# A change to a kernel

A Trainium2 kernel in raw Bass. Each change is traced through the code before it is run; then its result is given, and at the end why.

## The inputs

From the reference program:

~~~python
D_MODEL = 1024
BATCH = 1
SEQ = 256
DEPTH = 2
HEAD_DIM = 64
MOBA_HEADS = D_MODEL // (2 * HEAD_DIM)
MOBA_BLOCK = 256
MOBA_TOPK = 3
NSA_HEADS = D_MODEL // (2 * HEAD_DIM)
NSA_KV_GROUPS = 2
NSA_HEADS_PER_GROUP = NSA_HEADS // NSA_KV_GROUPS
NSA_CMP_BLOCK = 32
NSA_CMP_STRIDE = 16
NSA_CMP_HIDDEN = 256
NSA_SLC_BLOCK = 64
NSA_TOPN = 16
NSA_WINDOW = 512
NSA_FORCE_SCORE = 1e6
FOX_HEADS = D_MODEL // HEAD_DIM
D_FF = 4 * D_MODEL
REL_BUCKETS = 32
REL_MAX_DISTANCE = 1024
QUERY_BLOCK = 128
SEQ_ALIGN = MOBA_BLOCK
RMS_EPS = 1e-5
NEG_INF = -1e30
MOBA_W = MOBA_HEADS * HEAD_DIM
NSA_W = NSA_HEADS * HEAD_DIM
NSA_KV_W = NSA_KV_GROUPS * HEAD_DIM
EVEN_SPLITS = (MOBA_W, MOBA_W, MOBA_W, NSA_W) + (NSA_KV_W,) * 6 + (3 * NSA_HEADS,)
EVEN_IN = sum(EVEN_SPLITS)
FOX_W = FOX_HEADS * HEAD_DIM
ODD_SPLITS = (FOX_W, FOX_W, FOX_W, FOX_HEADS)
ODD_IN = sum(ODD_SPLITS)
N_BIAS_HEADS = MOBA_HEADS + NSA_HEADS
DEPTH_2 = 1
D_MIX = D_MODEL
D_POOL = D_MIX // 2
Q_BLOCK = 128
def setup_inputs(seed=0):
    out = dict(first_inputs(seed))
    for name, value in second_inputs(seed + 1).items():
        if name != "x":
            out[name + "_2"] = value
    return out
def setup_inputs(seed=0):
    import zlib
    import numpy as np
    out = dict(_drawn_inputs(seed))
    spreads = {}
    factors = {'mix_norm': 5.207,
     'cmp_pos_k': 8.0,
     'final_norm': 2.842,
     'b_ada_2': 2.908,
     'g_ffn1_2': 7.293,
     'g_mix_2': 4.866,
     'pool_scale_2': 6.509,
     'g_ffn2_2': 7.564}
    for name, (base, spread) in spreads.items():
        noise = np.random.default_rng([zlib.crc32(name.encode()), seed]).standard_normal(out[name].shape)
        drawn = base * np.exp(spread * noise) if base else spread * noise
        out[name] = jnp.asarray(drawn.astype(out[name].dtype))
    for name, factor in factors.items():
        out[name] = (out[name] * factor).astype(out[name].dtype)
    return out
~~~

## The kernel

This version passes the check below. Parts that the changes do not touch are left out, as marked.

~~~python
# ... lines 1 to 4 stand in the diff
F32 = mybir.dt.float32
F32R = mybir.dt.float32r
ALU = mybir.AluOpType
ACT = mybir.ActivationFunctionType
AX_X = mybir.AxisListType.X
P = 128
T = 256
TT = T // P
D = 1024
KT = D // P
HD = 64
HEADS = 8
# ... lines 17 to 20 left out
N_CMP = 15
V1W = 792
BIG = 1e30
SW = 384
REL = 2 * P + T - 1
# ... lines 26 to 35 left out
ADA_PIECE = 512
ADA_W = 9 * D
COLS = {}
N_COLS = 0
for _name, _n in [("cmp_w2", 256), ("mix0", 8), ("mlp0", 8), ("mix1", 8), ("mlp1", 8), ("gf1", 8), ("gmix", 8), ("gf2", 8),
                  ("pool_scale", 4), ("pos", 32), ("c", 8), ("row_ok", 2),
                  ("w_pool", 512), ("w_forget", 128), ("ident", 128)]:
    COLS[_name] = N_COLS
    N_COLS += _n
PAIR = 3 * HD
NSA_V = 4 * PAIR
# ... lines 47 to 53 stand in the diff
        base = [-(-nc.sbuf_base // 64) * 64]
        def place(name, shape, dt=F32, at=None):
            size = -(-int(np.prod(shape[1:])) * 4 // 64) * 64
            if at is None:
                at = base[0]
                base[0] += size
            t = nc.alloc_sbuf_tensor_at(name, list(shape), dt, offset=at)
            return t
        def sem(name):
            return ctx.enter_context(nc.semaphore(name))
        raw = place("raw", [P, RING, UNIT])
# ... lines 65 to 87 left out
        acc_ada = place("acc_ada", [P, ADA_W])
# ... lines 89 to 92 left out
        fmask = place("fmask", [P, T])
        par_at = base[0]
        par = place("par", [P, N_COLS])
        cmp_bias = place("cmp_bias", [P, 16, 16], at=fmask_at)
        kc = place("kc", [P, 2, 2, 16], F32R)
        vcmp = place("vcmp", [16, 2, HD], at=V_at + 4 * VW["even"] * 4)
# ... lines 99 to 104 left out
        inv_gates = place("inv_gates", [P, TT, 24])
        gates_e = place("gates_e", [P, TT, 24], at=probT_lo_at + 512)
        stat = place("stat", [P, 16, 2])
        modc = place("modc", [P, 9 * KT])
        gainc = place("gainc", [P, 3 * KT])
        silu_c = place("silu_c", [P, KT])
        wf_hi = place("wf_hi", [P, KT, 16], F32R, at=probT_lo_at)
        wf_lo = place("wf_lo", [P, KT, 16], F32R, at=probT_lo_at + KT * 16 * 4)
        fz = place("fz", [16, 4, T], at=tok_at)
        cum = place("cum", [16, T], at=tok_at + 4 * T * 4)
        cum_r = place("cum_r", [112, T], F32R, at=par_at + COLS["cmp_w2"] * 4)
        pick_r = place("pick_r", [112, 2, 16], F32R, at=gates_at)
# ... lines 117 to 128 stand in the diff
        prob = work[:, 2 * SW:6 * SW].rearrange("p (b c) -> p b c", b=4)
        hid_act = work[:, 0:1536].rearrange("p (b c) -> p b c", b=3)
        hid_f = work[:, 1536:2048]
        shifted = work[:, 0:1024].rearrange("p (b c) -> p b c", b=2)
        pair = work[:, 0:1024].rearrange("p (v g t) -> p v g t", v=2, g=2)
        blk = work[:, 1024:1984].rearrange("p (v j n) -> p v j n", v=2, j=16)
        hid30 = place("hid30", [30, 2, 256], at=qkv_at + (8 + 6) * 2 * T * 4)
        pcT = [place(f"pcT{c}", [16, 2, T], at=at_) for c, at_ in enumerate((
            qkv_at + (8 + 6) * 2 * T * 4, qkv_at + (8 + 7) * 2 * T * 4, qkv_at + (16 * 2 + 6) * T * 4,
            V_at + 4 * VW["even"] * 4 + 2 * HD * 4))]
        assert 4 * VW["even"] + 2 * HD + 2 * T <= 3 * TT * D
        pc = cmp_bias
        def pc_(name, n, k=0):
            return par[:, COLS[name] + k:COLS[name] + k + n]
        ident = pc_("ident", P)
        cw2 = pc_("cmp_w2", 256).rearrange("p (v t d) -> p v t d", v=2, t=2)
# ... lines 145 to 155 stand in the diff
        probsT_hi = sem("probsT_hi")
        raw_landed = [sem(f"raw_landed{i}") for i in range(RING)]
        hi_ready = sem("hi_ready")
        lo_ready = sem("lo_ready")
        unit_used = sem("unit_used")
        feat_taken = sem("feat_taken")
        values_taken = sem("values_taken")
        hid_ready = sem("hid_ready")
        h_ready = sem("h_ready")
        sumsq = sem("sumsq")
        mean_ready = sem("mean_ready")
        root_ready = sem("root_ready")
        sums_done = sem("sums_done")
        rows_scaled = sem("rows_scaled")
        bank_turned = sem("bank_turned")
        act_high = sem("act_high")
        act_split = sem("act_split")
        dve_step = sem("dve_step")
        act_step = sem("act_step")
        pool_step = sem("pool_step")
        rel_rows = sem("rel_rows")
# ... lines 177 to 184 stand in the diff
        hidc_ready = sem("hidc_ready")
        ckv_done = sem("ckv_done")
        ckv_taken = sem("ckv_taken")
        cscores = sem("cscores")
        cshifted = sem("cshifted")
        cprobs = sem("cprobs")
        cscaled = sem("cscaled")
        cprobsT = sem("cprobsT")
        cprobsT_sb = sem("cprobsT_sb")
        gates_exp = sem("gates_exp")
        scores_done = sem("scores_done")
# ... lines 196 to 212 left out
        mod_done = sem("mod_done")
        mod_taken = sem("mod_taken")
        gate_done = sem("gate_done")
        gate_taken = sem("gate_taken")
        gain_ready = sem("gain_ready")
        dil_landed = sem("dil_landed")
        row_landed = sem("row_landed")
        pooled_done = sem("pooled_done")
        pooled_taken = sem("pooled_taken")
        out_ready = sem("out_ready")
        out_stored = sem("out_stored")
# ... lines 224 to 229 stand in the diff
            at = (part * TT + t) * VW[kind] + c0
            return bass.AP(V_all, at, [list(V_all[:, 0:1].ap[0])] + [list(c) for c in counts])
        def value_moves(kind):
            moves = []
            for t in range(TT):
                if kind != "dil":
                    moves.append((t, 2 * t, 512, 0, [[PAIR, 4], [2 * HD, 2], [1, HD]], "p (a b c) -> p a b c", dict(b=2, c=HD)))
                if kind == "even":
                    moves.append((t, 2 * t + 1, 256, NSA_V + HD, [[2 * HD, 4], [1, HD]], "p (a c) -> p a c", dict(c=HD)))
                else:
                    moves.append((t, 2 * t + 1, 512, 0 if kind == "dil" else 4 * PAIR, [[PAIR, 4], [2 * HD, 2], [1, HD]],
# ... lines 241 to 256 stand in the diff
        SCALE_LAG, TURN_LAG, ROUND_LAG, PV_LAG = 1, 3, 4, 5
        TURN = {n: 4 * i for i, n in enumerate(
            ["mix0", "even_out", "mlp0", "mix1", "fox_out", "mlp1", "gf1", "gmix", "dil_out", "gf2"])}
        BANK = {"mix0": 0, "mlp0": 4, "mix1": 8, "mlp1": 12, "gf1": 16, "gmix": 20, "pooled": 24, "gf2": 26}
        NORM = {n: 2 * i for i, n in enumerate(
            ["mix0", "mlp0", "mix1", "mlp1", "final", "gf1", "gmix", "gf2", "last"])}
        EPS = {n: (1e-5 if n in ("mix0", "mlp0", "mix1", "mlp1", "final") else 1e-6) for n in NORM}
        SUMS = {n: 3 * i for i, n in enumerate(["out_even", "mlp0", "out_fox", "mlp1", "glu0", "out_dil", "glu1"])}
        feat_before = {}
        n = 0
        for name, k in (("qk_moba", 4), ("q_nsa", 4), ("mlp0", FF1), ("qk_fox", 8), ("mlp1", FF1),
# ... lines 268 to 272 left out
        V_PHASE = {"even": "v_even", "fox": "v_fox", "dil": "uv_dil"}
        V_BEFORE = {"even": 0, "fox": 4, "dil": 8}
# ... lines 275 to 277 left out
        def _(sp):
            for t in range(TT):
                sp.dma_start(h[:, t, :], x[t * P:(t + 1) * P, :]).then_inc(x_landed[t], 16)
            sp.dma_start(par[:, :], cols[:, :]).then_inc(par_landed, 16)
            for u in range(RING):
                sp.dma_start(raw[:, u, :], stream[u]).then_inc(raw_landed[u], 16)
            with sp.Fori(1, N_UNITS // RING) as i:
                for s in range(RING):
                    sp.wait_ge(lo_ready, i * RING + (s - RING + 1))
                    sp.dma_start(raw[:, s, :], stream[i * RING + s]).then_inc(raw_landed[s], 16)
            for u in range(N_UNITS - N_UNITS % RING, N_UNITS):
                sp.wait_ge(lo_ready, u - RING + 1)
                sp.dma_start(raw[:, u % RING, :], stream[u]).then_inc(raw_landed[u % RING], 16)
            for t in range(TT):
                sp.wait_ge(out_ready, t + 1)
                sp.dma_start(out[t * P:(t + 1) * P, :], tok[:, t, :]).then_inc(out_stored, 16)
            sp.wait_ge(out_stored, 16 * TT)
        @block.gpsimd
        def _(pool):
            pool.memset(ones[:, :], 1.0).then_inc(pool_step, 1)
            pool.wait_ge(pool_step, 1)
# ... lines 299 to 308 stand in the diff
            n_ada = ADA_W // ADA_PIECE * KT
            for nb in range(ADA_W // ADA_PIECE):
                c0 = ADA_W - ADA_PIECE * (nb + 1)
                if c0 == 4 * D - ADA_PIECE:
                    pool.wait_ge(logits_ready, EVEN[1])
                    pool.memset(acc_ada[:, 0:4 * D], 0.0).then_inc(pool_step, 1)
                    pool.wait_ge(pool_step, 4)
                    pool.dma_start(acc_ada[0:1, 0:4 * D], b_ada[:, 0:4 * D]).then_inc(bada_landed, 16)
                    pool.wait_ge(bada_landed, 32)
                for k in range(KT):
                    v = KT * nb + k
# ... lines 320 to 324 left out
                    acc = acc_ada[:, c0:c0 + ADA_PIECE]
                    pool.tensor_tensor(acc, acc, part, ALU.add).then_inc(ada_step, 1)
                    pool.wait_ge(ada_step, 2 * v + 2)
                    if v + 2 < n_ada:
                        pool.dma_start(ada_raw[:, s, :], ada[v + 2]).then_inc(ada_landed[s], 16)
        @block.scalar
        def _(act):
            steps = [0]
            def chain(ins):
                steps[0] += 1
                ins.then_inc(act_step, 1)
                act.wait_ge(act_step, steps[0])
# ... lines 337 to 363 left out
            def turn(name, gain, shift=None):
                n, m = BANK[name], TURN[name]
                for c in range(4):
# ... lines 367 to 369 left out
                    for k in range(2):
                        kt = 2 * c + k
                        src = ps[4 + c][:, k * T:(k + 1) * T]
                        if shift is None:
                            ins = nc.scalar.activation(a_hi[:, kt, :], src, ACT.Identity,
                                                       scale=gain[:, kt:kt + 1])
                        else:
                            ins = nc.scalar.activation(shifted[:, c % 2, k * T:(k + 1) * T], src, ACT.Identity,
                                                       bias=shift[:, kt:kt + 1], scale=gain[:, kt:kt + 1])
                    ins.then_inc(act_high, 1)
            def outputs(n_heads, pooled=False):
                act.wait_ge(pv_done, n_heads)
                for c in range(4):
                    src = pooled_y[:, c, :] if pooled and c < 2 else ps[c][:, :]
                    nc.scalar.activation(a_hi[:, 2 * c:2 * c + 2, :], src, ACT.Copy).then_inc(act_high, 1)
            def stack(j, tile, scale, keys):
                for b in range(2):
                    src = ps[4 + j % 4][64 * b:64 * b + 64, :].rearrange("p (a b) -> p a b", a=2)
                    two = k_two if keys else q_two
                    for half in ((b, 1 - b) if keys else (b,)):
                        ins = nc.scalar.activation(two[64 * half:64 * half + 64, tile:tile + 2, b, :], src, ACT.Copy, scale=scale)
# ... lines 391 to 399 left out
            def values(kind):
                last = FIRST[V_PHASE[kind]] + 4
                advance(last + 2)
                for t, bank, w, c0, counts, form, sizes in value_moves(kind):
                    act.wait_ge(unit_used, last)
                    nc.scalar.activation(v_cols(kind, 0, t, c0, counts), ps[bank][:, 0:w].rearrange(form, **sizes),
                                         ACT.Copy).then_inc(val_hi, 1)
            def take_gate(j, banks):
                v = 3 * j + ADA_GATE
                for n in range(2):
                    act.wait_ge(gate_done, 2 * j + n + 1)
                    nc.scalar.activation(acc_ada[:, v * D + 512 * n:v * D + 512 * n + 512], ps[banks[n]][:, :],
                                         ACT.Copy, scale=(1.0 if j == 1 else 0.5)).then_inc(gate_taken, 1)
            def soft(first, last, between=None):
                for i in range(first, last + ROUND_LAG):
# ... lines 415 to 420 left out
                    if i < last:
# ... lines 422 to 425 left out
                        for t, lo, hi in ((1, 0, 256), (0, 256, 384)):
                            kk = k + 8 * t
                            ins = nc.scalar.activation(prob[:, i % 4, lo:hi], logit[:, i % 2, lo:hi], ACT.Exp, scale=-1.0,
                                                       bias=low[:, kk:kk + 1], accum_out=den[:, kk:kk + 1])
# ... lines 430 to 447 left out
            def glu(name):
# ... lines 449 to 467 left out
                        if i is None:
                            advance(a + k + 1)
                        else:
                            round_in_loop(i, 6, a + k)
                n_loop = (FF2 - 1) // 2 - (1 if last else 0)
                with act.Fori(0, n_loop) as i:
                    block_(i, 0)
                    block_(i, 1)
                sent[0] = u0 + 2 + 6 * n_loop + 2
                if last:
                    block_(None, 2 * n_loop)
# ... lines 479 to 501 stand in the diff
                act.wait_ge(unit_used, u0 + j + 1)
                stack(j, 4 + 2 * (j % 2), -0.125 if j < 2 else 1.0, j == 2)
            advance(u0 + 3 + RING)
            act.wait_ge(unit_used, u0 + 4)
            for v in range(2):
                for g in range(2):
                    src = ps[7][64 * g:64 * g + 64, v * T:(v + 1) * T]
                    nc.scalar.activation(pair[0:64, v, g, :], src, ACT.Copy)
                    ins = nc.scalar.activation(pair[64:128, v, g, 0:T - 1], src[:, 1:T], ACT.Copy)
            ins.then_inc(feat_taken, 1)
# ... lines 512 to 539 left out
            act.dma_start(fmask[:, :], fox_mask).then_inc(mask_landed, 16)
# ... lines 541 to 548 left out
            def forget():
                act.wait_ge(fz_taken, 1)
                chain(nc.scalar.activation(fz[:, 2, :], fz[:, 1, :], ACT.Exp))
                nc.scalar.activation(fz[:, 3, :], fz[:, 2, :], ACT.Ln, bias=1.0).then_inc(fz_exp, 1)
# ... lines 553 to 567 left out
            act.dma_start(dil_b, dil_bias).then_inc(dil_landed, 16)
            act.dma_start(poolm, pool_mat).then_inc(dil_landed, 16)
# ... lines 570 to 580 left out
            values("dil")
# ... lines 582 to 604 left out
        def _(dve):
            steps = [0]
            def chain(ins):
                steps[0] += 1
                ins.then_inc(dve_step, 1)
                dve.wait_ge(dve_step, steps[0])
# ... lines 611 to 619 left out
            def norm(name, sums=None, gate=None, gain=None, dst=None, done=None):
# ... lines 621 to 647 left out
                def scale(t):
# ... lines 649 to 653 left out
                    else:
                        nc.vector.scalar_tensor_tensor(out=dst[:, t, :], in0=h[:, t, :], scalar=y, in1=gain,
# ... lines 656 to 666 left out
            def turn(name, gain=None):
                n = TURN[name]
                for c in range(4):
                    dve.wait_ge(act_high, n + c + 1)
                    if gain is None:
                        src, tiles = shifted[:, c % 2, :].rearrange("p (a b) -> p a b", a=2), slice(2 * c, 2 * c + 2)
                        chain(nc.vector.tensor_copy(a_hi[:, tiles, :], src))
                        ins = nc.vector.tensor_tensor(a_lo[:, tiles, :], src, a_hi[:, tiles, :].bitcast(F32), ALU.subtract)
# ... lines 675 to 680 left out
            def outputs(name, pooled=False):
                n = TURN[name]
                for c in range(4):
                    dve.wait_ge(act_high, n + c + 1)
                    src = pooled_y[:, c, :] if pooled and c < 2 else ps[c][:, :]
                    nc.vector.tensor_tensor(a_lo[:, 2 * c:2 * c + 2, :], src.rearrange("p (a b) -> p a b", a=2),
                                            a_hi[:, 2 * c:2 * c + 2, :].bitcast(F32), ALU.subtract).then_inc(act_split, 1)
            def stack(j, tile, scale, keys):
                for b in range(2):
                    rows_ = slice(64 * b, 64 * b + 64)
                    src = ps[4 + j % 4][rows_, :].rearrange("p (a b) -> p a b", a=2)
                    hi = (k_two if keys else q_two)[rows_, tile:tile + 2, b, :]
                    dst = k_lo[rows_, tile:tile + 2, :] if keys else q_two[64 * (1 - b):64 * (1 - b) + 64, tile:tile + 2, b, :]
                    ins = nc.vector.scalar_tensor_tensor(out=dst, in0=src, scalar=scale, in1=hi.bitcast(F32),
# ... lines 695 to 705 left out
            def values(kind):
# ... lines 707 to 709 left out
                for part in range(2):
                    for t in range(TT):
                        nc.vector.memset(v_cols(kind, part, t, HD, [[PAIR, 8 if kind == "fox" else 4], [1, HD]]).bitcast(F32), 0.0)
                        if kind == "even":
                            nc.vector.memset(v_cols(kind, part, t, NSA_V, [[2 * HD, 5], [1, HD]]).bitcast(F32), 0.0)
                for k, (t, bank, w, c0, counts, form, sizes) in enumerate(value_moves(kind)):
                    dve.wait_ge(val_hi, V_BEFORE[kind] + k + 1)
                    nc.vector.tensor_tensor(v_cols(kind, 1, t, c0, counts), ps[bank][:, 0:w].rearrange(form, **sizes),
                                            v_cols(kind, 0, t, c0, counts).bitcast(F32), ALU.subtract).then_inc(values_taken, 1)
            def heads_(first, last, between=None):
                for i in range(first, last + ROUND_LAG):
                    if i < last:
                        k, bias = heads[i][0], heads[i][5]
                        dve.wait_ge(scores_done, i + 1)
                        if i >= 2:
                            dve.wait_ge(probs_ready, i - 1)
# ... lines 726 to 732 stand in the diff
                    if first <= j < last:
                        k, gate = heads[j][0], heads[j][6]
                        w, d = wgt[:, k:k + 9:8], den[:, k:k + 9:8]
                        dve.wait_ge(probs_ready, j + 1)
                        if gate is None:
                            nc.vector.reciprocal(w, d).then_inc(weight_ready, 1)
                        else:
                            chain(nc.vector.tensor_tensor(w, gate, d, ALU.mult))
                            nc.vector.reciprocal(w, w).then_inc(weight_ready, 1)
                    m = i - ROUND_LAG
                    if m >= first:
# ... lines 744 to 746 left out
                    if first <= j < last:
                        dve.wait_ge(weight_ready, j + 1)
                        for t, lo, hi in ((1, 0, 256), (0, 256, 384)):
                            kk = heads[j][0] + 8 * t
                            p_ = prob[:, j % 4, lo:hi]
# ... lines 752 to 762 left out
            def mlp(name):
# ... lines 764 to 766 left out
                def hidden(slot, f, x):
# ... lines 768 to 770 left out
                    src = hid_act[:, slot, :]
                    nc.vector.tensor_tensor(hid_f, src, src, ALU.mult).then_inc(hid_ready, 1)
# ... lines 773 to 810 left out
                        take_rest(i * 6 + (a + 3), (a + 3) % RING)
                        take_rest(i * 6 + (a + 4), (a + 4) % RING)
                n_loop = (FF2 - 1) // 2 - (1 if last else 0)
                with dve.Fori(0, n_loop) as i:
                    block_(i, 0)
                    block_(i, 1)
                sent[0] = u0 + 2 + 6 * n_loop + 2
                if last:
                    block_(None, 2 * n_loop)
                    block_(None, 2 * n_loop + 1)
            nc.vector.memset(kc[:, :, :, 15:16].bitcast(F32), 0.0)
# ... lines 822 to 832 stand in the diff
                advance(FIRST["q_nsa"] + j + RING)
                dve.wait_ge(feat_hi, f_hi["q_nsa"] + j + 1)
                stack(j, 4 + 2 * (j % 2), -0.125 if j < 2 else 1.0, j == 2)
            advance(FIRST["q_nsa"] + 3 + RING)
            dve.wait_ge(feat_taken, feat_before["q_nsa"] + 4)
            for v in range(2):
                pos = pc_("pos", 16, 16 * v)
                for g in range(2):
                    src = bass.AP(work, v * 512 + g * T, [list(pair[:, v, g, :].ap[0]), [2, 16], [16, 15]])
                    dst = blk[:, v, :, 15 * g:15 * g + 15]
                    chain(nc.vector.tensor_tensor(dst, src, pos.unsqueeze(2).to_broadcast([P, 16, 15]), ALU.add))
                chain(nc.vector.tensor_copy(blk_hi[:, v], blk[:, v]))
                nc.vector.tensor_tensor(blk_lo[:, v], blk[:, v], blk_hi[:, v].bitcast(F32), ALU.subtract).then_inc(blocks_ready, 1)
            values("even")
            dve.wait_ge(gates_exp, 1)
            nc.vector.tensor_scalar(inv_gates[:, :, :], gates_e[:, :, :], 1.0, None, ALU.add).then_inc(dve_step, 1)
            steps[0] += 1
            advance(FIRST["cmp"] + 4 + 2)
            def compressed(i):
# ... lines 852 to 855 left out
                if i == 1:
# ... lines 857 to 861 left out
                    nc.vector.tensor_tensor(pc[:, :, 0:15], pc[:, :, 0:15], low[:, 0:16].unsqueeze(2).to_broadcast([P, 16, 15]),
                                            ALU.subtract).then_inc(cshifted, 1)
                if i == 3:
                    dve.wait_ge(cprobs, 1)
                    chain(nc.vector.tensor_reduce(den[:, 0:16], pc[:, :, 0:15], AX_X, ALU.add))
                    w0 = wgt[:, 0:16].rearrange("p (t h) -> p t h", t=2)
                    d0 = den[:, 0:16].rearrange("p (t h) -> p t h", t=2)
                    chain(nc.vector.tensor_tensor(w0, inv_gates[:, :, :].rearrange("p t (h b) -> p t h b", b=3)[:, :, :, 0], d0, ALU.mult))
                    chain(nc.vector.reciprocal(w0, w0))
                    for t in range(TT):
                        nc.vector.tensor_scalar(w0[:, t, :], w0[:, t, :], pc_("row_ok", 1, t), None, ALU.mult).then_inc(dve_step, 1)
                    steps[0] += 2
# ... lines 874 to 880 stand in the diff
            norm("mlp0", sums="out_even")
            turn("mlp0", gain=pc_("mlp0", KT))
            mlp("mlp0")
            norm("mix1", sums="mlp0")
            turn("mix1", gain=pc_("mix1", KT))
            nc.vector.tensor_copy(wf_hi[:, :, :], wf).then_inc(wf_ready, 1)
            dve.wait_ge(wf_ready, 1)
# ... lines 888 to 893 stand in the diff
            def forget_sums():
                dve.wait_ge(fz_exp, 1)
                chain(nc.vector.tensor_scalar(fz[:, 0, :], fz[:, 0, :], 0.0, None, ALU.min))
                chain(nc.vector.tensor_tensor(fz[:, 0, :], fz[:, 0, :], fz[:, 3, :], ALU.subtract))
                chain(nc.vector.memset(fz[:, 1, :], 1.0))
                chain(nc.vector.tensor_tensor_scan(cum[:, :], fz[:, 1, :], fz[:, 0, :], 0.0, ALU.mult, ALU.add))
                chain(nc.vector.memset(cum_r[:, :].bitcast(F32), 0.0))
                chain(nc.vector.memset(pick_r[:, :, :].bitcast(F32), 0.0))
                for r in (0, 64):
                    chain(nc.vector.tensor_copy(cum_r[r:r + 16, :], cum[:, :]))
                    nc.vector.tensor_tensor(cum_r[r + 32:r + 48, :], cum[:, :], cum_r[0:16, :].bitcast(F32), ALU.subtract).then_inc(cum_ready, 1)
# ... lines 905 to 918 left out
            norm("final", sums="mlp1", gain=row[:, :], dst=h, done=(h_ready, 2))
# ... lines 920 to 925 left out
            norm("gmix", sums="glu0", gate=acc_ada[:, 2 * D:3 * D])
            turn("gmix")
            features("qk_dil", 2)
            values("dil")
# ... lines 930 to 934 left out
            norm("gf2", sums="out_dil", gate=acc_ada[:, 5 * D:6 * D])
# ... lines 936 to 938 left out
            norm("last", sums="glu1", gate=acc_ada[:, 8 * D:9 * D], gain=row[:, :], dst=tok, done=(out_ready, 1))
        @block.tensor
        def _(pe):
            def three(dst, l_hi, l_lo, r_hi, r_lo, start, stop):
                nc.tensor.matmul(dst, l_hi, r_lo, start=start, stop=False)
                nc.tensor.matmul(dst, l_lo, r_hi, start=False, stop=False)
                return nc.tensor.matmul(dst, l_hi, r_hi, start=False, stop=stop)
# ... lines 946 to 998 left out
            def modulation(j):
                for k in range(3 * j * KT, (3 * j + 2) * KT):
                    ins = nc.tensor.matmul(ps[MOD_BANK[j]][:, k:k + 1], acc_ada[:, k * P:(k + 1) * P], ones[:, 0:1], start=True, stop=True)
                ins.then_inc(mod_done, 1)
            def gate_rows(j, banks):
                v = 3 * j + ADA_GATE
                for n in range(2):
                    nc.tensor.matmul(ps[banks[n]][:, :], ones[:, :], acc_ada[:, v * D + 512 * n:v * D + 512 * n + 512],
# ... lines 1007 to 1013 left out
            def attend(first, last, values, kind, between=None):
                fox = kind == "fox"
                for i in range(first, last + PV_LAG):
                    if i < last:
                        _, qt_, kt_, b = heads[i][:4]
                        if kind != "dil" and first + 1 <= i < first + TURN_LAG:
# ... lines 1020 to 1024 left out
                        for t, lo, w in ((1, 0, 256), (0, 256, 128)):
                            qs = slice(t * P, (t + 1) * P)
                            nc.tensor.matmul(bank[:, lo:lo + w], q_two[:, qt_, b, qs], k_two[:, kt_, b, 0:w], start=True, stop=False)
                            ins = nc.tensor.matmul(bank[:, lo:lo + w], q_two[half, qt_, b, qs], k_lo[half, kt_, 0:w],
                                                   start=False, stop=not fox)
                            if fox:
                                hf = i - first
                                rows_ = slice(64 * b, 64 * b + 48)
                                pick, minus = pick_r[rows_, 0, hf:hf + 1], pick_r[rows_, 1, hf:hf + 1]
                                nc.tensor.matmul(bank[:, lo:lo + w], pick.to_broadcast([48, P]), cum_r[rows_, 0:w],
                                                 start=False, stop=False)
                                ins = nc.tensor.matmul(bank[:, lo:lo + w], cum_r[rows_, qs],
                                                       minus.to_broadcast([48, w]), start=False, stop=True)
# ... lines 1038 to 1041 left out
                    if first <= j < last:
# ... lines 1043 to 1045 left out
                        for c, src in enumerate((256, 0, 128)):
                            ins = nc.tensor.transpose(ps[4 + j % 2][:, c * P:(c + 1) * P], prob[:, j % 4, src:src + P], ident)
                        ins.then_inc(probsT_done, 1)
                    j = i - PV_LAG
                    if j >= first:
# ... lines 1051 to 1054 left out
                        c0 = feat % 2 * T
                        bank = ps[feat // 2]
                        if first == EVEN[0] and j >= HEADS and (j - HEADS) % 4 == 0:
                            if j == HEADS:
                                pe.wait_ge(cprobsT_sb, 4)
                            for half in range(2):
                                hh = 2 * (feat - 4) + half
                                nc.tensor.matmul(bank[64 * half:64 * half + 64, c0:c0 + T], vcmp[0:15, hh // 4, :], pcT[hh // 2][0:15, hh % 2, :],
                                                 start=True, stop=False)
                        pe.wait_ge(probsT_ready, j + 1)
                        three(bank[:, c0:c0 + T], standing(kind, 0, 0, v0), standing(kind, 1, 0, v0), probT_hi[:, j % 2, 0:T],
                              probT_lo[:, j % 2, 0:T], opens, False)
                        ins = three(bank[:, c0 + P:c0 + T], standing(kind, 0, 1, v0), standing(kind, 1, 1, v0),
                                    probT_hi[:, j % 2, T:SW], probT_lo[:, j % 2, T:SW], False, closes)
                        ins.then_inc(pv_done, 1)
            TURNED = ["mix0", "mlp0", "mix1", "mlp1", "gf1", "gmix", "gf2"]
# ... lines 1071 to 1086 stand in the diff
                v, half = j // 2, j % 2
                u = u0 + j
                pe.wait_ge(lo_ready, u + 1)
                pe.wait_ge(blocks_ready, v + 1)
                pe.wait_ge(feat_taken, 8)
                wh = w_hi[:, u % RING, :].rearrange("p (k c) -> p k c", k=8)
                wl = w_lo[:, u % RING, :].rearrange("p (k c) -> p k c", k=8)
                for k in range(8):
                    ins = three(ps[4 + v][0:30, 0:256], blk_hi[:, v, 8 * half + k, :], blk_lo[:, v, 8 * half + k, :],
                                wh[:, k, :], wl[:, k, :], half == 0 and k == 0, half == 1 and k == 7)
                ins.then_inc(unit_used, 1)
# ... lines 1098 to 1104 left out
            def compressed(i):
# ... lines 1106 to 1116 left out
                if i == 1:
                    pe.wait_ge(ckv_taken, 3)
                    for t in range(TT):
                        for hh in range(HEADS):
                            k, g = 8 * t + hh, hh // 4
                            q_ = q_two[:, 4 + hh % 4, g, t * P:(t + 1) * P]
# ... lines 1123 to 1125 left out
                if 6 <= i < 10:
# ... lines 1127 to 1130 left out
                    for k in range(4):
                        hh, t = 2 * c + k // 2, k % 2
                        ins = nc.tensor.transpose(ps[2 + c % 2][0:15, k * P:(k + 1) * P], pc[:, 8 * t + hh, 0:15], ident)
# ... lines 1134 to 1235 left out
            attend(*DIL, values=10, kind="dil", between=pool_and_modulation)
# ... lines 1237 to 1239 left out
def rel_buckets(d):
    n = np.maximum(d, 0)
    nf = np.maximum(n, 1).astype(np.float32)
    large = 16 + (np.log(nf / np.float32(16)) / np.float32(np.log(64.0)) * np.float32(16)).astype(np.int32)
    return np.where(n < 16, n, np.minimum(large, 31))
def shape_constants():
    f = np.float32
    def pick(d):
        m = np.zeros((33, d.size), f)
        b = rel_buckets(d)
        m[b, np.arange(d.size)] = -1.0
# ... lines 1251 to 1259 stand in the diff
    ok = (dist >= 0) & (count > 0)
    logs = np.log(np.where(ok, count, 1.0))
    dil = np.stack([np.where(ok, dist * 2.0 ** -(hh + 1) - logs, BIG) for hh in range(HEADS)], axis=1).astype(f)
    tt = np.arange(T)
    pool = np.zeros((P, 4, TT, T), f)
    for g, w in enumerate((2, 4, 8, 16)):
        m = ((tt[:, None] <= tt[None, :]) & (tt[:, None] > tt[None, :] - w)) / np.minimum(tt[None, :] + 1, w)
# ... lines 1267 to 1273 stand in the diff
        return w.reshape(KT, P, n, T).transpose(2, 1, 0, 3).reshape(n, P, UNIT)
    def rows(w):
        n, width = w.shape[0] // T, w.shape[1]
        u = w.reshape(n, 2, P, width).transpose(0, 2, 1, 3).reshape(n, P, 2 * width)
        if 2 * width < UNIT:
            u = np.concatenate([u, np.zeros((n, P, UNIT - 2 * width), u.dtype)], axis=2)
        return u
    def mlp(w1, w2):
        first, second = feats(w1), rows(w2)
        order = [first[0:1]]
        for j in range(FF1 - 1):
# ... lines 1285 to 1293 left out
    nq = w[:, 1536:2048].reshape(D, 2, 4, HD).transpose(0, 2, 1, 3).reshape(D, 512)
    c = {n: w[:, 2048 + 128 * i:2176 + 128 * i] for i, n in enumerate(("kc", "vc", "ks", "vs", "kw", "vw"))}
    parts = [feats(w[:, 0:1024])]
    parts += [feats(np.concatenate([nq, c["ks"], c["kw"], c["kc"], c["vc"]], axis=1))]
    parts += [rows(np.concatenate([w[:, 1024:1536], c["vs"], c["vw"], w[:, 2816:2840]], axis=1))]
    parts += [feats(a[n][0].reshape(2, 1024, 256).transpose(1, 0, 2).reshape(1024, 512)) for n in ("cmp_k_w1", "cmp_v_w1")]
    parts += [rows(a["even_w_out"][0])]
    parts += mlp(a["mlp_w1"][0], a["mlp_w2"][0])
    wo = a["odd_w_in"][0]
    parts += [feats(wo[:, 0:2048]), rows(wo[:, 2048:3072]), rows(a["odd_w_out"][0])]
    parts += mlp(a["mlp_w1"][1], a["mlp_w2"][1])
    parts += glu(a["w1_gate_2"][0], a["w1_up_2"][0], a["w1_down_2"][0])
    w2 = a["w_in_2"][0]
    parts += [feats(w2[:, 512:1536]), rows(np.concatenate([w2[:, 0:512], w2[:, 1536:2048]], axis=1)), rows(a["w_out_2"][0])]
    parts += glu(a["w2_gate_2"][0], a["w2_up_2"][0], a["w2_down_2"][0])
    stream = np.concatenate(parts, axis=0)
    assert stream.shape == (N_UNITS, P, UNIT)
    n = ADA_W // ADA_PIECE
# ... lines 1312 to 1318 stand in the diff
        col(a["g_ffn1_2"][0]), col(a["g_mix_2"][0]), col(a["g_ffn2_2"][0]), col(a["pool_scale_2"][0]),
        col(a["cmp_pos_k"][0].reshape(-1)), col(a["cmp_pos_v"][0].reshape(-1)), col(a["c_2"][0]), row_ok,
        a["w_pool_2"][0].transpose(1, 0, 2).reshape(P, 512),
        wo[:, 3072:3088].reshape(KT, P, 16).transpose(1, 0, 2).reshape(P, 128), np.eye(P, dtype=np.float32)], axis=1)
# ... lines 1323 to 1329 stand in the diff
def kernel(**inputs):
    import concourse.bacc as bacc
    from concourse.bass_utils import run_bass_kernel_spmd
    arrays = {k: np.ascontiguousarray(v) for k, v in lay_out({k: np.asarray(v) for k, v in inputs.items()}).items()}
    nc = bacc.Bacc("TRN2", target_bir_lowering=False, num_devices=1)
    args = {k: nc.dram_tensor("in_" + k, v.shape, mybir.dt.from_np(v.dtype), kind="ExternalInput").ap() for k, v in arrays.items()}
    out = nc.dram_tensor("out", (T, D), F32, kind="ExternalOutput").ap()
    build(nc, out=out, **args)
    r = run_bass_kernel_spmd(nc, [{"in_" + k: v for k, v in arrays.items()}], core_ids=[0])
    return r.results[0]["out"].reshape(1, T, D)
~~~

## The check

Each version is built for the chip and then run in the instruction-level simulator with its race detector on. The run must end, and the outputs must be finite and agree with the reference within bounds. A version can fail by a data race, a semaphore race, a deadlock, NaN or inf, wrong values, a read of memory that it has not written, or a refusal by the build. The simulator fills memory that was never written with NaN and refuses most reads of bytes that still belong to an earlier tile. The race detector takes semaphore waits and drains, with what follows from them, as order. Queue order serves between TensorE's matmuls and transposes, except in the row-tile case below; on another engine it does not order a compute instruction's write after an earlier compute instruction's read, whatever the distance. It also counts as data races, when nothing orders them, two engines on one PSUM bank and 32-partition quadrant, reads included; two matmuls from different row tiles of one tiling mode into one bank and quadrant; and two Pool instructions in which different Q7 cores both read or both write the same 16 partitions, the cores being counted from each operand's start partition. A wait on an engine's compute instruction covers its earlier compute instructions. Most reads of SBUF or PSUM bytes last written under another tensor's name are refused, padding included.

## Change 1, to the kernel above

~~~diff
--- before.py
+++ after.py
@@ -1,4 +1,5 @@
 from contextlib import ExitStack
+from functools import partial
 import numpy as np
 import concourse.bass as bass
 from concourse import mybir
@@ -47,7 +48,7 @@
 VW = {"even": NSA_V + HD + 4 * 2 * HD, "fox": 8 * PAIR, "dil": 4 * PAIR}
 ADA_SHIFT, ADA_SCALE, ADA_GATE = 0, 1, 2
 SET_CMP, SET_MOBA, SET_SLC, SET_WIN, SET_FOX0, SET_FOX1, SET_DIL = range(7)
-def build(nc, stream, ada, cols, x, rel_table, rel_pick, cmp_pick, fox_mask, dil_bias, pool_mat,
+def build(nc, stream, ada, cols, x, rel_table, rel_pick, fox_mask, dil_bias, pool_mat,
           b_ada, b_forget, final_norm, g_final, out):
     ctx = ExitStack()
     with ctx:
@@ -117,12 +118,15 @@
         bfor = stat[0:16, 8, 0:1]
         relt = place("relt", [33, 16], at=qkv_at + (8 + 7) * 2 * T * 4)
         assert base[0] <= nc.sbuf_usable_end, (base[0], nc.sbuf_usable_end)
-        rel_bias = acc_ada[:, 0:16 * T].rearrange("p (a b) -> p a b", a=16)
+        rel_band = acc_ada[:, 0:16 * T].rearrange("p (a b) -> p a b", a=16)
+        def rel_bias(hh, c0):
+            return bass.AP(acc_ada, hh * T + T - 1 - c0, [list(acc_ada[:, 0:1].ap[0]), [-1, T - c0]])
+        def rel_late(c0, n):
+            return bass.AP(acc_ada, HEADS * T + T - 1 - c0, [list(acc_ada[:, 0:1].ap[0]), [T, HEADS], [-16, n]])
         dil_b = acc_ada[:, 0:2 * D].rearrange("p (a b) -> p a b", a=8)
         poolm = acc_ada[:, 3 * D:5 * D].rearrange("p (g k t) -> p g k t", g=4, k=2)
         rpick = work[0:33, 0:REL]
         rrow = work[0:16, 1024:1024 + REL]
-        cpick = acc_ada[0:33, 16 * T:16 * T + N_CMP * P]
         u_rows = tok[:, 0, :].rearrange("p (t c) -> p t c", t=TT)
         pooledT = tok[:, 1, :].rearrange("p (g t) -> p g t", g=4)
         logit = work[:, 0:2 * SW].rearrange("p (b c) -> p b c", b=2)
@@ -145,11 +149,11 @@
         w_pool = pc_("w_pool", 512).rearrange("p (g d) -> p g d", g=4)
         wf = pc_("w_forget", 128).rearrange("p (k h) -> p k h", k=KT)
         ps = [ctx.enter_context(nc.psum_tensor(f"bank{i}", [P, 512], F32)) for i in range(8)]
-        rel_dram = nc.dram_tensor("rel_scratch", (16, P, REL + 1), F32)
+        rel_dram = nc.dram_tensor("rel_scratch", (16, REL + 1), F32)
         par_landed = sem("par_landed")
         x_landed = [sem("x_landed0"), sem("x_landed1")]
         pick_landed = sem("pick_landed")
-        cpick_landed = sem("cpick_landed")
+        bfor_landed = sem("bfor_landed")
         mask_landed = sem("mask_landed")
         feat_hi = sem("feat_hi")
         val_hi = sem("val_hi")
@@ -177,8 +181,6 @@
         rel_rows_sb = sem("rel_rows_sb")
         rel_stored = sem("rel_stored")
         rel_landed = sem("rel_landed")
-        cbias_done = sem("cbias_done")
-        cbias_taken = sem("cbias_taken")
         blocks_ready = sem("blocks_ready")
         hidden_rows = sem("hidden_rows")
         hidden_turned = sem("hidden_turned")
@@ -224,6 +226,8 @@
         heads = []
         def head(s, hh, qt, kt, b, v0, bias, gate, feat, opens):
             heads.append((16 * s + hh, qt, kt, b, v0, bias, gate, feat, hh % 2, opens))
+        def dil_bias_of(hh, c0):
+            return dil_b[:, hh, c0:T]
         def pair_col(hh):
             return PAIR * (hh // 2) + HD * (hh % 2)
         def v_cols(kind, part, t, c0, counts):
@@ -241,16 +245,16 @@
                                   "p (a b c) -> p a b c", dict(b=2, c=HD)))
             return moves
         for hh in range(HEADS):
-            head(SET_MOBA, hh, hh // 2, hh // 2, hh % 2, pair_col(hh), rel_bias[:, hh, :], None, hh // 2, hh % 2 == 0)
+            head(SET_MOBA, hh, hh // 2, hh // 2, hh % 2, pair_col(hh), partial(rel_bias, hh), None, hh // 2, hh % 2 == 0)
         for hh in range(HEADS):
             g = hh // 4
             for s, kt_, v, br in ((SET_SLC, 4, g, 1), (SET_WIN, 5, 2 + g, 2)):
-                head(s, hh, 4 + hh % 4, kt_, g, NSA_V + HD + 2 * HD * v - HD * (hh % 2), rel_bias[:, 8 + hh, :], inv_gates[:, :, 3 * hh + br],
+                head(s, hh, 4 + hh % 4, kt_, g, NSA_V + HD + 2 * HD * v - HD * (hh % 2), partial(rel_bias, 8 + hh), inv_gates[:, :, 3 * hh + br],
                      4 + hh // 2, False)
         for hh in range(2 * HEADS):
-            head(SET_FOX0 + hh // 8, hh % 8, hh // 2, hh // 2, hh % 2, pair_col(hh), fmask[:, :], None, hh // 2, hh % 2 == 0)
+            head(SET_FOX0 + hh // 8, hh % 8, hh // 2, hh // 2, hh % 2, pair_col(hh), lambda c0: fmask[:, c0:T], None, hh // 2, hh % 2 == 0)
         for hh in range(HEADS):
-            head(SET_DIL, hh, hh // 2, hh // 2, hh % 2, pair_col(hh), dil_b[:, hh, :], None, 4 + hh // 2, hh % 2 == 0)
+            head(SET_DIL, hh, hh // 2, hh // 2, hh % 2, pair_col(hh), partial(dil_bias_of, hh), None, 4 + hh // 2, hh % 2 == 0)
         EVEN = (0, 24)
         FOX = (24, 40)
         DIL = (40, 48)
@@ -299,10 +303,13 @@
             pool.memset(relt[32:33, :], 1.0).then_inc(pool_step, 1)
             for s in range(2):
                 pool.dma_start(ada_raw[:, s, :], ada[s]).then_inc(ada_landed[s], 16)
-            pool.wait_ge(cbias_taken, 1)
+            pool.wait_ge(rel_rows_sb, 1)
+            pool.dma_start(rel_dram[:, 0:REL], rrow).then_inc(rel_stored, 16)
             pool.wait_ge(pool_step, 2)
             pool.memset(acc_ada[:, 4 * D:9 * D], 0.0).then_inc(pool_step, 1)
             pool.wait_ge(pool_step, 3)
+            pool.wait_ge(rel_stored, 16)
+            pool.dma_start(rel_band, bass.AP(rel_dram, 0, [[1, P], [REL + 1, 16], [1, T]])).then_inc(rel_landed, 16)
             pool.dma_start(acc_ada[0:1, 4 * D:9 * D], b_ada[:, 4 * D:9 * D]).then_inc(bada_landed, 16)
             pool.wait_ge(bada_landed, 16)
             pool.wait_ge(silu_ready, 1)
@@ -479,23 +486,16 @@
                     block_(None, 2 * n_loop + 1)
             for dst, src in ((relt[0:32, :], rel_table), (rpick, rel_pick)):
                 act.dma_start(dst, src).then_inc(pick_landed, 16)
-            for dst, src in ((cpick, cmp_pick), (bfor[:, :], b_forget)):
-                act.dma_start(dst, src).then_inc(cpick_landed, 16)
+            act.dma_start(bfor[:, :], b_forget).then_inc(bfor_landed, 16)
             act.wait_ge(dve_step, 1)
             norm("mix0")
             act.wait_ge(rel_rows, 1)
             nc.scalar.activation(rrow, ps[0][0:16, 0:REL], ACT.Copy).then_inc(rel_rows_sb, 1)
-            act.wait_ge(rel_rows_sb, 1)
-            act.dma_start(rel_dram[:, :, 0:REL], rrow.unsqueeze(1).to_broadcast([16, P, REL])).then_inc(rel_stored, 16)
             advance(2)
             act.wait_ge(par_landed, 16)
             turn("mix0", gain=pc_("mix0", KT))
             nc.scalar.activation(silu_c[:, :], pc_("c", KT), ACT.Silu).then_inc(silu_ready, 1)
             features("qk_moba", 2)
-            act.wait_ge(rel_stored, 16)
-            for hh in range(16):
-                band = bass.AP(rel_dram, hh * P * (REL + 1) + P - 1, [[REL, P], [1, T]])
-                act.dma_start(rel_bias[:, hh, :], band).then_inc(rel_landed, 16)
             u0 = FIRST["q_nsa"]
             for j in range(3):
                 advance(u0 + j + RING)
@@ -726,7 +726,7 @@
                         for t, lo, hi in ((1, 0, 256), (0, 256, 384)):
                             kk = k + 8 * t
                             ins = nc.vector.tensor_tensor_reduce(
-                                logit[:, i % 2, lo:hi], ps[6 + i % 2][:, lo:hi], bias[:, 256 - (hi - lo):256],
+                                logit[:, i % 2, lo:hi], ps[6 + i % 2][:, lo:hi], bias(256 - (hi - lo)),
                                 1.0, 4 * BIG, ALU.add, ALU.min, low[:, kk:kk + 1])
                         ins.then_inc(logits_ready, 1)
                     j = i - SCALE_LAG
@@ -822,11 +822,6 @@
             chain(nc.vector.memset(stat[:, 9, :], 1.0))
             norm("mix0")
             advance(2)
-            dve.wait_ge(cbias_done, 1)
-            late = ps[2][:, 0:8 * N_CMP].rearrange("p (n c) -> p c n", n=N_CMP)
-            nc.vector.memset(cmp_bias[:, 0:8, 7:15], BIG)
-            nc.vector.tensor_copy(cmp_bias[:, 0:8, 0:7], late[:, :, 8:15])
-            nc.vector.tensor_copy(cmp_bias[:, 8:16, 0:15], late).then_inc(cbias_taken, 1)
             turn("mix0", gain=pc_("mix0", KT))
             features("qk_moba", 2)
             for j in range(3):
@@ -874,7 +869,12 @@
                     dve.wait_ge(dve_step, steps[0])
                     nc.vector.tensor_tensor(pc[:, :, 0:15], pc[:, :, 0:15], wgt[:, 0:16].unsqueeze(2).to_broadcast([P, 16, 15]),
                                             ALU.mult).then_inc(cscaled, 1)
-            dve.wait_ge(rel_landed, 16 * 16)
+            dve.wait_ge(rel_landed, 16)
+            nc.vector.memset(cmp_bias[:, 0:8, 7:15], BIG)
+            nc.vector.tensor_copy(cmp_bias[:, 0:8, 0:7], rel_late(159, 7))
+            nc.vector.tensor_copy(cmp_bias[:, 8:16, 0:15], rel_late(31, 15)).then_inc(dve_step, 1)
+            steps[0] += 1
+            dve.wait_ge(dve_step, steps[0])
             heads_(*EVEN, between=compressed)
             outputs("even_out")
             advance(FIRST["out_even"] + 4 + 1)
@@ -888,6 +888,7 @@
             nc.vector.tensor_tensor(wf_lo[:, :, :], wf, wf_hi[:, :, :].bitcast(F32), ALU.subtract).then_inc(wf_ready, 1)
             def forget_logits():
                 dve.wait_ge(fz_done, 1)
+                dve.wait_ge(bfor_landed, 16)
                 chain(nc.vector.tensor_scalar(fz[:, 0, :], ps[0][0:16, 0:T], bfor[:, 0:1], None, ALU.add))
                 chain(nc.vector.tensor_scalar(fz[:, 1, :], fz[:, 0, :], -1.0, None, ALU.mult))
                 nc.vector.tensor_tensor(fz[:, 1, :], fz[:, 1, :], fz[:, 0, :], ALU.min).then_inc(fz_taken, 1)
@@ -1071,16 +1072,11 @@
             pe.wait_ge(pick_landed, 32)
             pe.wait_ge(pool_step, 2)
             nc.tensor.matmul(ps[0][0:16, 0:REL], relt[:, :], rpick, start=True, stop=True).then_inc(rel_rows, 1)
-            pe.wait_ge(cpick_landed, 32)
-            for n in range(N_CMP):
-                ins = nc.tensor.matmul(ps[2][:, 8 * n:8 * n + 8], cpick[:, n * P:(n + 1) * P], relt[:, 8:16], start=True, stop=True)
-            ins.then_inc(cbias_done, 1)
             pe.wait_ge(par_landed, 16)
             norm_turn("mix0")
             features_phase("qk_moba", 4, TURN["mix0"])
             features_phase("q_nsa", 4)
             pe.wait_ge(rel_rows_sb, 1)
-            pe.wait_ge(cbias_taken, 1)
             rows_phase("v_even", V1W)
             u0 = FIRST["cmp"]
             for j in range(4):
@@ -1251,9 +1247,8 @@
         m[0:32, d < 0] = 0.0
         m[32, d < 0] = BIG
         return m
-    rel_pick = pick(255 - np.arange(REL))
+    rel_pick = pick(np.arange(REL) - P + 1)
     q = np.arange(P)
-    cmp_pick = np.concatenate([pick(P + q - (16 * n + 31)) for n in range(N_CMP)], axis=1)
     dist = P + q[:, None] - np.arange(T)[None, :]
     fox_mask = np.where(dist < 0, BIG, 0.0).astype(f)
     count = (dist <= 128).astype(f) + (dist % 4 == 0) + (dist % 16 == 0)
@@ -1267,7 +1262,7 @@
         m = (m - np.eye(T)).astype(f)
         pool[:, g] = m.reshape(TT, P, T).transpose(1, 0, 2)
     row_ok = (np.arange(T) >= 31).astype(f).reshape(TT, P).T
-    return rel_pick, cmp_pick, fox_mask, dil, pool, row_ok
+    return rel_pick, fox_mask, dil, pool, row_ok
 def lay_out(a):
     def feats(w):
         n = w.shape[1] // T
@@ -1312,7 +1307,7 @@
     ada = a["w_ada_2"][0].reshape(KT, P, n, ADA_PIECE).transpose(2, 0, 1, 3)[::-1].reshape(n * KT, P, ADA_PIECE)
     def col(v):
         return v.reshape(-1, P).T
-    rel_pick, cmp_pick, fox_mask, dil, pool, row_ok = shape_constants()
+    rel_pick, fox_mask, dil, pool, row_ok = shape_constants()
     w2s = np.stack([a[n][0].reshape(2, P, HD) for n in ("cmp_k_w2", "cmp_v_w2")]).transpose(2, 0, 1, 3).reshape(P, 256)
     cols = np.concatenate([
         w2s, col(a["mix_norm"][0]), col(a["mlp_norm"][0]), col(a["mix_norm"][1]), col(a["mlp_norm"][1]),
@@ -1323,7 +1318,7 @@
     assert cols.shape == (P, N_COLS)
     return {
         "stream": stream, "ada": ada, "cols": cols, "x": a["x"][0], "rel_table": a["rel_bias"],
-        "rel_pick": rel_pick, "cmp_pick": cmp_pick, "fox_mask": fox_mask, "dil_bias": dil, "pool_mat": pool,
+        "rel_pick": rel_pick, "fox_mask": fox_mask, "dil_bias": dil, "pool_mat": pool,
         "b_ada": a["b_ada_2"], "b_forget": a["odd_b_forget"][0].reshape(16, 1),
         "final_norm": a["final_norm"], "g_final": a["g_final_2"],
     }
~~~

### Trace

1. Hunks in order.
 - `partial` is imported, and `cmp_pick` leaves `build`.
 - `rel_band` covers `acc_ada[:, 0:4096]`. `rel_bias(hh, c0)` and `rel_late(c0, n)` are backwards access patterns over it. `cpick` goes.
 - `rel_dram` shrinks to (16, 512). `cpick_landed` becomes `bfor_landed`, and `cbias_done` and `cbias_taken` go.
 - The head tuples carry functions of `c0`.
 - Pool stores `rrow`, waits `rel_stored` and loads the band with one DMA.
 - ACT loses the store, the wait on `rel_stored` and 16 band DMAs.
 - DVE calls `bias(...)`. The early `cmp_bias` build moves behind `rel_landed`, whose target is now 16.
 - `forget_logits` waits `bfor_landed`.
 - PE loses the 15 `cpick` matmuls into `ps[2]` and its waits.
 - `rel_pick` is reordered, and the host outputs follow.

2. Band contents. REL = 2*128+256-1 = 511, and `pick(np.arange(REL) - P + 1)` gives column j distance j-127. The load `[[1, P], [REL + 1, 16], [1, T]]` puts row element hh*512+p+t at (p, hh, t), so the distance is p+t-127. The highest index in a row is 127+255 = 382, inside the stored 0..510. The destination is [128, 16, 256], and the shapes agree.

3. Does `rel_bias` give the key order? For t = 1, c0 = 0: key c reads t = 255-c, distance p+128-c, which is P+q-key. For t = 0, `256 - (hi - lo)` = 128: key i reads 127-i, distance p-i. The last key, 127, reads element 0. Both ranges stay in the head's 256 columns. On legality, the Trainium skill's SBUF page takes one start and step/count pairs per operand and reports a backwards VectorE read that behaved on the chip. The partition step comes from dim 0 of `acc_ada`, as required.

4. `rel_late`. With (31, 15), block n reads 224-16n, distance q+97-16n = 128+q-(16n+31); n = 14 reads element 0. With (159, 7), it reads 96-16n, distance q-16n-31; n = 6 reads 0. Blocks 7..14 of the first query tile have negative distances (q-143 at best -16), and the memset supplies `BIG`. The outer step T over 8 heads starts at head 8. The values match the removed copies.

5. `cmp_bias` now forms after `values("even")`. The three writes cover disjoint columns: 0:8 by 7:15, 0:8 by 0:7, and 8:16 by 0:15. The last one increments `dve_step`, `steps[0]` grows by one, and the wait follows before `heads_`. That wait covers the earlier writes. The count closes.

6. Can the new Pool wait lock up? Pool has already raised `pool_step` to 2, which PE needs for the `rel_rows` matmul. `pick_landed` comes from ACT's DMAs. ACT then writes `rrow` and raises `rel_rows_sb`. None of this needs a later Pool instruction. `rel_stored` reaches 16 from one DMA, and the band follows; `rel_landed` reaches 16, the new target. No cycle appears in the printed lines.

7. DRAM ordering: the load reads what the store wrote, and `pool.wait_ge(rel_stored, 16)` stands between them. The band covers 0:4D while the memset and bias row cover 4D:9D, so these are disjoint. The later `memset(acc_ada[:, 0:4 * D])` waits `logits_ready` 24, which follows every DVE bias read and the `cmp_bias` copies.

8. `bfor`: the DMA raises `bfor_landed` to 16 and DVE waits for it before its read. PE no longer needs that transfer. `ps[2]` loses both its writer and its DVE reader together, so no orphan wait on `cbias_taken` remains: those in Pool and PE are gone.

9. The removed ACT block carried `act.wait_ge(rel_stored, 16)`. What else did it protect? The source of the store is `rrow = work[0:16, 1024:1024 + REL]`, columns 1024..1534 of partitions 0..15. The next use of those bytes is `blk = work[:, 1024:1984]`, written by DVE as `chain(nc.vector.tensor_tensor(dst, src, pos..., ALU.add))` with `dst = blk[:, v, :, 15 * g:15 * g + 15]`. For v = 0, g = 0, row 0 this is columns 1024..1038, on all 128 partitions. It overlaps the DMA's source.

10. Does something still order the store's read before that write? DVE's waits there are `advance(FIRST["q_nsa"] + 3 + RING)` and `dve.wait_ge(feat_taken, feat_before["q_nsa"] + 4)`. The fourth `feat_taken` increment comes from ACT's `pair` copies. Before the change ACT had waited `rel_stored` 16 ahead of those, so the chain was store complete, ACT, `feat_taken`, DVE. Now ACT goes from `features("qk_moba", 2)` straight to the `q_nsa` stacks without it.

11. Other routes. `rel_stored` is waited only by Pool in the printed lines. After that wait Pool signals only through `rel_landed`, `bada_landed`, `ada_step` and later stages. `pool_step` 3 is raised before the wait, so it proves nothing. DVE's `rel_landed` wait stands after `values("even")`, well after `blk`. PE waits `rel_rows_sb`, which says only that `rrow` was written, not that the DMA has read it. The stream units come from SP with `lo_ready` and are independent of Pool. The bodies of `advance` and `features` are left out, but they are generic and unchanged, and in the earlier version the store's completion was carried by the removed ACT wait.

12. Could issue order or elapsed time serve? The Trainium skill's DMA page gives only the full completion increment as proof that a transfer is done. A long gap of feature phases does not create an edge. The v = 1 half of `blk` starts at column 1504 and overlaps `rrow` too, up to 1534.

13. Weighing: arithmetic, DRAM order, semaphore totals and the `cmp_bias` timing hold. The unordered pair is Pool's DMA read of `rrow` against DVE's first `blk` write. It exists on every schedule because no wait connects them, even if the values usually come out right. The forecast is a data race on `work`, columns from 1024, partitions 0..15.

Verdict before the run: it fails with a data race (chance of passing: 10 in 100).

### Result

The version failed with a data race.

~~~text
RaceCondition: Single-core race (core 0)
WRITE(work_57) without proper synchronization with prior op READ(work_57) that updates rel_stored to 16, but this WRITE only waited on rel_stored >= 0. The prior op is SDMA packets on SWDGE queue 0 (qPoolDynamic) engines 0,1,2,3,4,5,6,7,8,9,10,11,12,13,14,15 (#2 on engine 0).
Prior Instruction I-158 :  PL DMACopy wait:S[rel_rows_sb]>=1 out=[dt.float32@rel_scratch_set:[[512, 16], [1, 511]]] in=[dt.float32@work_57_set+1024:[[3072, 16], [1, 511]]] queue=qPoolDynamic mode=Copy oob_is_err=True cce_op=AluOpType.bypass single_packet=False ant_dge_precooked=False  update:S[rel_stored]+=16
Current Instruction I-2250 : DVE TensorTensor wait:S[feat_taken]>=8 out=[dt.float32@work_57_set+1024:[[3072, 128], [30, 16], [1, 15]]] in=[dt.float32@work_57_set:[[3072, 128], [2, 16], [16, 15]], dt.float32@par_72_set+316:[[1126, 128], [1, 16], [0, 15]]] op=AluOpType.add  update:S[dve_step]++1
~~~

## Trying a fix

Steps 9 to 11 found this: I-158 is Pool's store reading `rrow`, I-2250 is DVE's first `blk` write at `work` column 1024, and its `feat_taken` 8 no longer carries `rel_stored` 16. DVE must wait for the store itself, just before that write.

~~~diff
--- before.py
+++ after.py
@@ -831,4 +831,5 @@
             advance(FIRST["q_nsa"] + 3 + RING)
             dve.wait_ge(feat_taken, feat_before["q_nsa"] + 4)
+            dve.wait_ge(rel_stored, 16)
             for v in range(2):
                 pos = pc_("pos", 16, 16 * v)
~~~

The full count of 16 proves that the store has read `rrow`, so both `blk` halves follow it, and later writers of these columns likely follow DVE. One DMA alone raises `rel_stored`, and it depends only on `rel_rows_sb`, so neither the count nor a cycle is a concern. The remaining risk is a hidden second fault: the earlier band load into `acc_ada`, or the backwards reads in `rel_bias` and `rel_late`. Their printed arithmetic and order hold. Chance of passing: 87 in 100.

The patched version passed the check.

The run confirms that the added wait closes the race and that no further fault shows in the simulator; the patched version was not run on a chip. It cures the fault: Pool keeps the store and the band load, and DVE gives up only the freedom to start `blk` before the store completes. The forecast's "it depends only on `rel_rows_sb`" is too narrow: `pool.wait_ge(pool_step, 1)` also precedes the store. Its "likely" on later writers rests on left-out lines.

## Why change 1 failed

The deciding rule comes from the check and from the Trainium skill's DMA page: of the values of a DMA's semaphore, only the full completion increment proves that the transfer is done, and a compute instruction that overwrites a DMA's source must be ordered after the DMA's read, as by a wait for that count, directly or through a chain of waits. Before the change, ACT's `act.wait_ge(rel_stored, 16)`, ahead of its `pair` copies, supplied the chain.

The hazard is real on a chip: a late store would copy block features into `rel_dram`, and the biases would be wrong. How often the store is that late was not run.

The trace in hindsight. The forecast of a data race was right. Steps 9 and 10 decided it, and they hold.

Recounted: `rrow` ends at column 1534, the second `blk` half starts at 1504, and the distances of blocks 7 to 14 in the first query tile, which the memset fills, are at most -16.

Step 13's "even if the values usually come out right" is a guess that no run shows. Step 11 assumes that the left-out `advance` and `features` carry no such wait; the message supports that. The pass of the patched version settles the doubts on band arithmetic, the `rel_landed` target of 16 and deadlock, for the simulator and for the version as a whole.

To carry over. When the wait on a DMA's completion moves to another engine or is removed, list every later write to the DMA's source bytes and every later use of its destination. Trace whether the old wait reached each of them through some other semaphore, and whether anything that remains still orders it.
